# A change to a kernel

A Trainium2 kernel in Tile for eight cores. Each change is traced through the code before it is run; then its result is given, and at the end why.

## The inputs

From the reference program:

~~~python
D_MODEL = 1024
BATCH = 1
SEQ = 512
DEPTH = 1
HEAD_DIM = 64
SWA_HEADS = 8
SWA_KV_HEADS = 2
SWA_WINDOW = 128
SB_HEADS = 8
BLOCK = 128
SWA_Q = SWA_HEADS * HEAD_DIM
SWA_KV = SWA_KV_HEADS * HEAD_DIM
SB_W = SB_HEADS * HEAD_DIM
MIX_WIDTH = SWA_Q + SB_W
IN_COLS = SWA_Q + 2 * SWA_KV + 3 * SB_W
PEER_HEADS = 8
PEER_KEY_DIM = 256
PEER_N_KEYS = 128
PEER_N_EXPERTS = PEER_N_KEYS * PEER_N_KEYS
PEER_TOPK = 16
PEER_BLOCK = 128
DEEPNORM_ALPHA = (2.0 * DEPTH) ** 0.25
DEEPNORM_BETA = (8.0 * DEPTH) ** -0.25
LN_EPS = 1e-5
kernel_name = "hybrid_swa_stickbreak_peer_deepnorm_adaln"
_first_inputs = setup_float32
_narrow_inputs = setup_float32
~~~

The reference program's inputs, by name, type and shape, before any split over the cores:

~~~text
x: bfloat16 [1, 512, 1024]
c: bfloat16 [1, 1024]
w_ada: bfloat16 [1, 1024, 6144]
b_ada: bfloat16 [1, 6144]
w_in: bfloat16 [1, 1024, 2304]
swa_sinks: bfloat16 [1, 8]
group_norm_a: bfloat16 [1, 512]
group_norm_b: bfloat16 [1, 512]
w_out: bfloat16 [1, 1024, 1024]
ln1_g: bfloat16 [1, 1024]
ln1_b: bfloat16 [1, 1024]
peer_w_q: bfloat16 [1, 1024, 2048]
peer_sub_keys: bfloat16 [1, 8, 2, 128, 128]
peer_u: bfloat16 [1, 16384, 1024]
peer_v: bfloat16 [1, 16384, 1024]
ln2_g: bfloat16 [1, 1024]
ln2_b: bfloat16 [1, 1024]
~~~

## The kernel

This version passes the check below. Parts that the changes do not touch are left out, as marked.

~~~python
from contextlib import ExitStack
import ml_dtypes
import numpy as np
import concourse.bass as bass
import concourse.tile as tile
from concourse import mybir
from concourse.masks import make_identity
F32 = mybir.dt.float32
BF = mybir.dt.bfloat16
I32 = mybir.dt.int32
AF = mybir.ActivationFunctionType
OP = mybir.AluOpType
AX = mybir.AxisListType
GROUPS = [list(range(8))]
ALPHA = 2.0 ** 0.25
EPS = 1e-5
NEG = -1e30
def input_shard_spec():
    all8 = ("core_a", "core_b", "hbm")
    return {
        "swa_sinks": (None, all8),
        "c": (None, all8),
        "w_ada": (None, all8, None),
        "peer_w_q": (None, None, all8),
        "peer_sub_keys": (None, all8, None, None, None),
        "peer_u": (None, all8, None),
        "peer_v": (None, all8, None),
    }
def _swa_bias():
    q = np.arange(128)[:, None]
    kk = np.arange(256)[None, :]
    dist = 128 + q - kk
    valid = (dist >= 0) & (dist < 128)
    tabs = []
    for h in range(8):
        slope = 2.0 ** (-(h + 1))
        tabs.append(np.where(valid, -slope * dist, NEG))
    return np.stack(tabs).astype(ml_dtypes.bfloat16)
def _a2a(tc, out, in_, pattern="R p S f -> S p R f", repeat=False, sizes=None):
    kw = dict(repeat=pattern) if repeat else dict(rearrange=pattern)
    with tc.collective(replica_groups=GROUPS, shared_outs=[out], sems=1) as cc:
        (recv,) = cc.sems
        inc = cc.remote_dma_broadcast_einops(out, in_, remote_sem=recv, sizes=sizes, **kw)
        cc.wait_inc(recv, inc, acquire=[out])
def kernel(tc: tile.TileContext, ins: dict, outs: list) -> None:
    nc = tc.nc
    V, S, G, T, SY = nc.vector, nc.scalar, nc.gpsimd, nc.tensor, nc.sync
    ET = mybir.EngineType
    out = outs[0]
    bias_tab = nc.inline_tensor(_swa_bias(), name="swa_bias_tab")
    def after(inst, dep, why):
        tc.add_manual_dep(inst.ins, dep.ins.name,
                          mybir.DependencyInfo(mybir.DependencyClass.Sync, mybir.DependencyReason.DATA), reason=why)
# ... lines 54 to 59 left out
    ):
        E = early_stack.enter_context(tc.sbuf_pool(name="early", bufs=1))
        def ps(shape, dt=F32, name="ps"):
            return PS.tile(shape, dt, name=name, tag="ps")
        def pu(shape, dt=F32, name="pu"):
            return PU.tile(shape, dt, name=name, tag="pu")
        def nosync(inst, dep, why):
            tc.add_manual_dep(inst.ins, dep.ins.name,
                              mybir.DependencyInfo(mybir.DependencyClass.NoSync, mybir.DependencyReason.DATA), reason=why)
        sched = tc.manual_schedule(engines={ET.PE, ET.Activation, ET.DVE, ET.SP})
        sched.__enter__()
        wada1 = E.tile([128, 2048], BF, name="wada1")
        SY.dma_start(out=wada1[:], in_=ins["w_ada"][0][:, 0:2048])
        c_sb = E.tile([128, 1], BF, name="c_sb")
        SY.dma_start(out=c_sb[:], in_=ins["c"][0, :].rearrange("(p k) -> p k", k=1))
        bada = [E.tile([16, 128], BF, name="bada1"), E.tile([32, 128], BF, name="bada2")]
        b_src = ins["b_ada"][0, :].rearrange("(j p) -> j p", p=128)
        SY.dma_start(out=bada[0][:], in_=b_src[0:16, :])
        xall = E.tile([128, 4, 1024], BF, name="xall")
        x_src = ins["x"][0].rearrange("(a p) d -> p a d", p=128)
        for a in range(2):
            SY.dma_start(out=xall[:, a, :], in_=x_src[:, a, :])
        SY.dma_start(out=xall[:, 2, :], in_=x_src[:, 2, :])
        pid = SY.partition_id()
        cs = E.tile([128, 1], BF, name="cs")
        cs_i = S.activation(cs[:], c_sb[:], AF.Silu)
        nosync(S.preload_act_table_set("natural_log_exp_and_others"), cs_i, "one table set from here")
        ident = P.tile([128, 128], BF, name="ident")
        make_identity(nc, ident[:])
        onesm = P.tile([128, 128], BF, name="onesm")
        V.memset(onesm[:], 1.0 / 1024)
        blk1 = P.tile([128, 128], BF, name="blk1")
# ... lines 92 to 94 left out
        epsc = P.tile([128, 1], F32, name="epsc")
        V.memset(epsc[:], EPS)
        negone = E.tile([128, 128], BF, name="negone")
        V.memset(negone[:], -1.0)
        id8 = E.tile([32, 32], BF, name="id8")
        V.tensor_scalar(out=id8[:], in0=ident[0:32, 0:32], scalar1=0.125, scalar2=None, op0=OP.mult)
        is_scale = E.tile([16, 128], BF, name="is_scale")
        V.memset(is_scale[:], 1.0)
        G.affine_select(out=is_scale[:], in_=is_scale[:], pattern=[[0, 128]], compare_op=OP.is_ge,
                        fill=0.0, base=-8, channel_multiplier=1)
        negtri = E.tile([128, 128], BF, name="negtri")
        G.affine_select(out=negtri[:], in_=negone[:], pattern=[[-1, 128]], compare_op=OP.is_ge,
                        fill=0.0, base=0, channel_multiplier=1)
        causal = E.tile([128, 128], BF, name="causal")
# ... lines 109 to 111 left out
        xT = E.tile([128, 8, 512], BF, name="xT")
        def x_transpose(a):
            for kh in range(2):
                px = ps([128, 4, 128], BF, name="px")
                for j in range(4):
                    T.transpose(px[:, j, :], xall[:, a, (4 * kh + j) * 128:(4 * kh + j + 1) * 128], ident[:])
                dst = xT[:, 4 * kh:4 * kh + 4, 128 * a:128 * a + 128]
                if kh == 0:
                    V.tensor_copy(out=dst, in_=px[:])
                else:
                    S.copy(out=dst, in_=px[:])
        def warm(n):
            scr = ps([128, 512], name="scr")
            for _ in range(n):
                T.matmul(scr[:], lhsT=onesm[:], rhs=onesm[:].unsqueeze(1).to_broadcast([128, 4, 128]), start=True, stop=True)
        def ada_mm(wt, n, terms):
            pa = pu([128, n], name="pa")
            for j in range(n):
                T.matmul(pa[:, j:j + 1], lhsT=wt[:, j * 128:(j + 1) * 128], rhs=cs[:], start=(j == 0), stop=False,
                         skip_group_check=True)
            for i, bt in enumerate(terms):
                mm = T.matmul(pa[:], lhsT=bt[:], rhs=id8[0:n, 0:n], start=False,
                              stop=(i == len(terms) - 1), skip_group_check=True)
            return pa, mm
        def ada_gather(pa, n, tag):
            al = P.tile([128, n], F32, name="ada_l" + tag)
            inst = V.tensor_copy(out=al[:], in_=pa[:])
            ag = P.tile([128, 8, n], F32, name="adaG" + tag)
            _a2a(tc, ag[:], al[:], "R p f -> S p R f", repeat=True)
            return inst, ag
        def ada_sum(ag, n, tag):
            ada = P.tile([128, n], F32, name="ada" + tag)
            V.tensor_reduce(out=ada[:], in_=ag[:].rearrange("p r f -> p f r"), axis=AX.X, op=OP.add)
            return ada
        warm(8)
        pa1, ada_mm_i = ada_mm(wada1, 16, [bada[0], is_scale])
        after(SY.dma_start(out=xall[:, 3, :], in_=x_src[:, 3, :]), ada_mm_i, "small exchange first")
        sink_b = E.tile([128, 1], BF, name="sink_b")
        SY.dma_start(out=sink_b[:], in_=ins["swa_sinks"][0:1, :].to_broadcast([128, 1]))
        ada_i, ag1 = ada_gather(pa1, 16, "1")
        x_transpose(0)
        x_transpose(1)
        negid = E.tile([128, 128], BF, name="negid")
        V.tensor_scalar(out=negid[:], in0=ident[:], scalar1=-1.0, scalar2=None, op0=OP.mult)
        selr = E.tile([128, 8, 16], F32, name="selr")
        G.iota(selr[:], pattern=[[-16, 8], [-1, 16]], base=0, channel_multiplier=1, allow_small_or_imprecise_dtypes=True)
        V.tensor_scalar(out=selr[:], in0=selr[:], scalar1=0.0, scalar2=None, op0=OP.is_equal)
        sel = P.tile([128, 16], BF, name="sel")
        with nc.allow_low_precision(reason="0/1 selector"):
# ... lines 161 to 164 left out
        NT = [512 - 128 * kb for kb in range(4)]
# ... lines 166 to 174 left out
        wp = E.tile([128, 8, 6, 64], BF, name="wp")
# ... lines 176 to 179 left out
        for n, off in enumerate(offs):
            d = SY.dma_start(out=wp[:, :, n, :], in_=w_in[:, :, bass.ds(off, 64)])
            after(d, ada_i, "small exchange first")
            if n == 3:
                bias = E.tile([128, 256], BF, name="bias")
                SY.dma_start(out=bias[:], in_=bias_tab[bass.ds(pid, 1), :, :].rearrange("o p k -> (o p) k"))
        uraw = []
        u_src = ins["peer_u"][0].rearrange("(i j) d -> j i d", j=128)
        def load_u():
            il2 = len(uraw)
            if il2 < 5:
                t = E.tile([128, 2, 1024], BF, name="uraw", bufs=5)
            else:
                t = P.tile([128, 2, 1024], BF, name="urawl", tag="urawl", bufs=3)
            uraw.append(t)
            return SY.dma_start(out=t[:], in_=u_src[:, 2 * il2:2 * il2 + 2, :])
        SY.dma_start(out=bada[1][:], in_=b_src[16:48, :])
        wada2 = E.tile([128, 4096], BF, name="wada2")
        SY.dma_start(out=wada2[:], in_=ins["w_ada"][0][:, 2048:6144])
        load_u()
        wo = P.tile([128, 8, 1024], BF, name="wo", tag="wo")
        def load_wo(hf):
            cols = slice(512 * hf, 512 * hf + 512)
            return [SY.dma_start(
                out=wo[64 * ty:64 * ty + 64, :, cols],
                in_=ins["w_out"][0, 512 * ty:512 * ty + 512, cols].rearrange("(h c) d -> c h d", c=64)) for ty in range(2)]
        load_wo(0)
        vecs = E.tile([40, 128], BF, name="vecs")
        for n, nm in enumerate(["ln1_g", "ln1_b", "ln2_g", "ln2_b"]):
            SY.dma_start(out=vecs[8 * n:8 * n + 8, :], in_=ins[nm][0, :].rearrange("(k p) -> k p", p=128))
        ln2r = P.tile([128, 2, 128], BF, name="ln2r")
        gnr = E.tile([8, 128], BF, name="gnr")
        for n, nm in enumerate(["group_norm_a", "group_norm_b"]):
            SY.dma_start(out=gnr[:, 64 * n:64 * n + 64], in_=ins[nm][0, :].rearrange("(h c) -> h c", c=64))
        hT = E.tile([128, 8, 512], BF, name="hT")
        for k in range(8):
# ... lines 216 to 219 left out
                                                   scalar2=ada1[:, k:k + 1], op0=OP.mult, op1=OP.add)
        KO = [0, 1, 2, 3, 4, 5, 6, 7]
        qT = E.tile([128, 512], BF, name="qT")
        kT = E.tile([128, 512], BF, name="kT")
        vv = E.tile([128, 4, 128], BF, name="vv")
        pq = ps([128, 512], name="pq")
        for k in KO:
            T.matmul(pq[:], lhsT=wp[:, k, 0:2, :], rhs=hT[:, k, :], start=(k == KO[0]), stop=(k == KO[7]))
        S.mul(out=qT[:], in_=pq[:], mul=0.125)
        for half in (1, 0):
            pk = ps([128, 256], name="pk")
            for k in KO:
                T.matmul(pk[:], lhsT=wp[:, k, 2:4, :], rhs=hT[:, k, 256 * half:256 * half + 256],
                         start=(k == KO[0]), stop=(k == KO[7]))
            if half:
                S.copy(out=kT[:, 256:512], in_=pk[:])
            else:
                V.tensor_copy(out=kT[:, 0:256], in_=pk[:])
        sink = E.tile([128, 1], F32, name="sink")
        V.tensor_copy(out=sink[:], in_=sink_b[:])
        uT = P.tile([128, 8, 2048], BF, name="uT", tag="uT")
        puts = {}
        def u_block(il, eng, evac=True, pool=pu):
            puts[il] = pool([128, 8, 128], BF, name="put")
            for k in range(8):
                T.transpose(puts[il][:, k, :], uraw[il // 2][:, il % 2, k * 128:(k + 1) * 128], ident[:])
            if evac:
                u_evac(il, eng)
        def u_evac(il, eng):
            put = puts[il]
            dst = uT[:, :, il * 128:(il + 1) * 128]
            if eng is V:
                V.tensor_copy(out=dst, in_=put[:])
            else:
                S.copy(out=dst, in_=put[:])
        def z_scores(kb):
            T.matmul(zt[kb], lhsT=kT[64:128, kb * 128:(kb + 1) * 128], rhs=qT[64:128, kb * 128:512],
                     start=False, stop=True, skip_group_check=True)
        ssb = E.tile([128, 4, 256], F32, name="ssb")
        mx = E.tile([128, 4], F32, name="mx")
        negm = E.tile([128, 4], F32, name="negm")
        den = E.tile([128, 4], F32, name="den")
        es = E.tile([128, 4], F32, name="es")
        pbf = E.tile([128, 4, 256], BF, name="pbf")
        pss = [None, None]
        def swa_scores(half):
            for qq in range(2):
                qb = 2 * half + qq
                k0 = max(0, (qb - 1) * 128)
                o0 = 128 if qb == 0 else 0
                T.matmul(pss[half][:, qq, o0:256], lhsT=qT[0:64, qb * 128:(qb + 1) * 128],
                         rhs=kT[0:64, k0:(qb + 1) * 128], start=False, stop=True, skip_group_check=True)
        def swa_bias(half):
            pss[half] = ps([128, 2, 256], name="pss")
            T.matmul(pss[half][:], lhsT=ident[:], rhs=bias[:].unsqueeze(1).to_broadcast([128, 2, 256]),
                     start=True, stop=False, skip_group_check=True)
        def swa_max(half):
            h2 = slice(2 * half, 2 * half + 2)
            for qb in (2 * half, 2 * half + 1):
                o0 = 128 if qb == 0 else 0
                V.tensor_reduce(out=mx[:, qb:qb + 1], in_=pss[half][:, qb % 2, o0:256], axis=AX.X, op=OP.max)
            V.tensor_scalar(out=negm[:, h2], in0=mx[:, h2], scalar1=sink[:], scalar2=-1.0, op0=OP.max, op1=OP.mult)
        def swa_exp(half):
            h2 = slice(2 * half, 2 * half + 2)
            for qb in (2 * half, 2 * half + 1):
                o0 = 128 if qb == 0 else 0
                S.activation(ssb[:, qb, o0:256], pss[half][:, qb % 2, o0:256], AF.Exp, bias=negm[:, qb:qb + 1],
                             accum_out=den[:, qb:qb + 1])
        def swa_sink(half):
            h2 = slice(2 * half, 2 * half + 2)
            S.activation(es[:, h2], negm[:, h2], AF.Exp, bias=sink[:])
        def swa_norm(half, engs):
            h2 = slice(2 * half, 2 * half + 2)
            V.tensor_tensor(out=den[:, h2], in0=den[:, h2], in1=es[:, h2], op=OP.add)
            V.reciprocal(out=den[:, h2], in_=den[:, h2])
            for qb, eng in zip((2 * half, 2 * half + 1), engs):
                o0 = 128 if qb == 0 else 0
                eng.tensor_scalar(out=pbf[:, qb, o0:256], in0=ssb[:, qb, o0:256], scalar1=den[:, qb:qb + 1],
                                  scalar2=None, op0=OP.mult)
        tab = E.tile([128, 1280], F32, name="tab")
        sph = E.tile([128, 1280], BF, name="sph")
        spl = E.tile([128, 1280], BF, name="spl")
        aT = E.tile([128, 1280], BF, name="aT")
        def softplus_act(g, step):
            kbs, zz, o, n = g
            sl = slice(o, o + n)
            if step == 0:
                S.activation(tab[:, sl], zz[:, 0:n], AF.Abs)
            elif step == 1:
                S.activation(tab[:, sl], tab[:, sl], AF.Exp, scale=-1.0)
            else:
                S.activation(tab[:, sl], tab[:, sl], AF.Ln, bias=1.0)
        def softplus_add(g):
            kbs, zz, o, n = g
            sl = slice(o, o + n)
            V.scalar_tensor_tensor(out=tab[:, sl], in0=zz[:, 0:n], scalar=0.0, in1=tab[:, sl], op0=OP.max, op1=OP.add)
        def softplus_hi(g):
            sl = slice(g[2], g[2] + g[3])
            V.tensor_copy(out=sph[:, sl], in_=tab[:, sl])
        def softplus_lo(g, eng):
            kbs, zz, o, n = g
            sl = slice(o, o + n)
            eng.tensor_tensor(out=spl[:, sl], in0=tab[:, sl], in1=sph[:, sl], op=OP.subtract)
        def accumulate(g):
            for kb in g[0]:
                for kb2 in range(3, kb - 1, -1):
                    c0 = (kb2 - kb) * 128
                    T.matmul(zt[kb][:, c0:NT[kb]], lhsT=(negtri if kb2 == kb else negone)[:],
                             rhs=sph[:, O0[kb2]:O0[kb2] + NT[kb2]], start=False, stop=False, skip_group_check=True)
            for kb in g[0]:
                T.matmul(zt[kb], lhsT=negid[:], rhs=spl[:, O0[kb]:O0[kb] + NT[kb]], start=False, stop=True,
                         skip_group_check=True)
        def attn_exp(g):
            kbs, zz, o, n = g
            S.activation(aT[:, o:o + n], zz[:, 0:n], AF.Exp)
        z_scores(3)
        z_scores(2)
        swa_bias(0)
        z_scores(1)
        swa_scores(0)
        z_scores(0)
        swa_bias(1)
        swa_scores(1)
        gA, gB, gC = groups
        for g, step in ((gA, 0), (gB, 0), (gA, 1), (gB, 1), (gA, 2), (gC, 0), (gB, 2)):
            softplus_act(g, step)
        swa_max(0)
        swa_max(1)
        pa2, _ = ada_mm(wada2, 32, [bada[1]])
        pv = ps([128, 4, 128], name="pv")
        for a in range(4):
            for k in range(8):
                T.matmul(pv[:, a, :], lhsT=hT[:, k, a * 128:(a + 1) * 128], rhs=wp[:, k, 4:6, :],
                         start=(k == 0), stop=(k == 7))
        swa_exp(0)
        swa_sink(0)
        softplus_act(gC, 1)
        softplus_act(gC, 2)
        swa_exp(1)
        swa_sink(1)
        ada2_i, ag2 = ada_gather(pa2, 32, "2")
        after(load_u(), ada2_i, "small exchange first")
        xo = E.tile([64, 1024], BF, name="xo")
        SY.dma_start(out=xo[:], in_=ins["x"][0, bass.ds(h64, 64), :])
        keys = E.tile([128, 2, 128], BF, name="keys")
        SY.dma_start(out=keys[:], in_=ins["peer_sub_keys"][0, 0].rearrange("p n c -> n p c"))
        load_u()
        wqh = P.tile([128, 8, 256], BF, name="wqh")
        wq_src = ins["peer_w_q"][0].rearrange("(k p) e -> p k e", p=128)
        SY.dma_start(out=wqh[:, 0:4, :], in_=wq_src[:, 0:4, :])
        softplus_add(gA)
        softplus_hi(gA)
        softplus_add(gB)
        softplus_hi(gB)
        softplus_lo(gA, G)
        softplus_lo(gB, G)
        accumulate(gA)
        u_block(0, S, evac=False)
        accumulate(gB)
        swa_norm(0, (G, G))
        V.tensor_copy(out=vv[:], in_=pv[:])
        softplus_add(gC)
        softplus_hi(gC)
        ppt = [ps([128, 4, 128], BF, name="ppt"), pu([128, 4, 128], BF, name="ppt")]
        pT = E.tile([128, 8, 128], BF, name="pT")
        def p_transpose(half):
            i0 = 4 * half
            for i in range(i0 + (half == 0), i0 + 4):
                T.transpose(ppt[half][:, i - i0, :], pbf[:, i // 2, (i % 2) * 128:(i % 2 + 1) * 128], ident[:])
        softplus_lo(gC, V)
        warm(1)
        attn_exp(gA)
        accumulate(gC)
        attn_exp(gB)
        swa_norm(1, (V, V))
        p_transpose(0)
        p_transpose(1)
        attn_exp(gC)
        S.copy(out=pT[:, 1:4, :], in_=ppt[0][:, 1:4, :])
        V.tensor_copy(out=pT[:, 4:8, :], in_=ppt[1][:])
        oT = E.tile([128, 512], BF, name="oT")
        po2 = ps([128, 512], name="po2")
        for qb in (3, 2, 1, 0):
            for kb in range(qb, -1, -1):
                c0 = O0[kb] + (qb - kb) * 128
                T.matmul(po2[64:128, qb * 128:(qb + 1) * 128], lhsT=vv[:, kb, 64:128], rhs=aT[:, c0:c0 + 128],
                         start=(kb == qb), stop=(kb == 0))
        po = [ps([128, 256], name="po") for _ in range(2)]
        def swa_pv(half):
            for qb in (2 * half, 2 * half + 1):
                for j in range(2):
                    if qb == 0 and j == 0:
                        continue
                    mm = T.matmul(po[half][0:64, qb % 2 * 128:(qb % 2 + 1) * 128], lhsT=vv[:, qb - 1 + j, 0:64], rhs=pT[:, 2 * qb + j, :],
                                  start=(j == 0 or qb == 0), stop=(j == 1))
            return mm
        swa_pv(0)
        pv_i = swa_pv(1)
        for d in load_wo(1):
            after(d, pv_i, "head exchange first")
        S.copy(out=oT[64:128, :], in_=po2[64:128, :])
        S.copy(out=oT[0:64, 0:256], in_=po[0][0:64, :])
        oT_i = V.tensor_copy(out=oT[0:64, 256:512], in_=po[1][0:64, :])
        u_block(1, S, evac=False)
        u_evac(0, S)
        oG = P.tile([128, 8, 64], BF, name="oG")
        _a2a(tc, oG[:], oT[:].rearrange("p (s t) -> p s t", s=8))
        iota_j = P.tile([128, 128, 8], BF, name="iota_j")
        G.iota(iota_j[:], pattern=[[1, 128], [0, 8]], base=0, channel_multiplier=0, allow_small_or_imprecise_dtypes=True)
        iota_n = P.tile([128, 128], I32, name="iota_n")
        G.iota(iota_n[:], pattern=[[1, 128]], base=0, channel_multiplier=0)
        RECT = [(0, 1, 16), (1, 1, 8), (2, 2, 5), (4, 4, 3), (8, 8, 1)]
        NC_ = sum(a * b for _, a, b in RECT)
        iota_c = P.tile([128, NC_], I32, name="iota_c")
        o = 0
        for r0, a, b in RECT:
            G.iota(iota_c[:, o:o + a * b], pattern=[[16, a], [1, b]], base=16 * r0, channel_multiplier=0)
            o += a * b
        iota_r = P.tile([128, 16, 64], BF, name="iota_r")
        G.iota(iota_r[:], pattern=[[1, 16], [0, 64]], base=0, channel_multiplier=0, allow_small_or_imprecise_dtypes=True)
        for n in range(3):
            after(load_u(), oT_i, "head exchange first")
        after(SY.dma_start(out=wqh[:, 4:8, :], in_=wq_src[:, 4:8, :]), oT_i, "head exchange first")
        vT = P.tile([128, 40], F32, name="vT")
        pvt = ps([128, 40], BF, name="pvt")
        T.transpose(pvt[:, 0:32], vecs[0:32, :], ident[0:32, 0:32])
        T.transpose(pvt[:, 32:40], gnr[:], ident[0:8, 0:8])
        V.tensor_copy(out=vT[:], in_=pvt[:])
        ada2 = ada_sum(ag2, 32, "2")
        s2p = P.tile([128, 8], F32, name="s2p")
        V.tensor_scalar(out=s2p[:], in0=ada2[:, 16:24], scalar1=1.0, scalar2=None, op0=OP.add)
        G2 = P.tile([128, 8], F32, name="G2")
        B2 = P.tile([128, 8], F32, name="B2")
        V.tensor_tensor(out=G2[:], in0=vT[:, 0:8], in1=s2p[:], op=OP.mult)
        V.tensor_tensor(out=B2[:], in0=vT[:, 8:16], in1=s2p[:], op=OP.mult)
        V.tensor_tensor(out=B2[:], in0=B2[:], in1=ada2[:, 8:16], op=OP.add)
        AGB = P.tile([128, 16], F32, name="AGB")
        V.tensor_scalar(out=AGB[:], in0=vT[:, 0:16], scalar1=ALPHA, scalar2=None, op0=OP.mult)
        u_block(2, S, pool=ps, evac=False)
        u_block(3, V, pool=ps, evac=False)
        u_evac(1, S)
        warm(1)
        def bc(ap, n, m):
            return ap.unsqueeze(2).to_broadcast([128, n, m])
        def bm(ap, n, m):
            return ap.unsqueeze(1).to_broadcast([128, n, m])
        sq = P.tile([128, 8, 64], BF, name="sq")
        sq_i = V.tensor_tensor(out=sq[:], in0=oG[:], in1=oG[:], op=OP.mult)
        oGg = P.tile([128, 8, 64], F32, name="oGg", tag="zg")
        V.tensor_tensor(out=oGg[:], in0=oG[:], in1=bc(vT[:, 32:40], 8, 64), op=OP.mult)
        pms = ps([128, 64], name="pms")
        for r in range(8):
            T.matmul(pms[:], lhsT=blk1[:], rhs=sq[:, r, :], start=(r == 0), stop=(r == 7))
        xTa = P.tile([128, 8, 64], F32, name="xTa")
        pxo = ps([128, 8, 64], BF, name="pxo")
        for k in range(8):
            T.transpose(pxo[:, k, :], xo[:, k * 128:(k + 1) * 128], ident[0:64, 0:64])
        g2b = E.tile([128, 8, 128], BF, name="g2b")
        g2b_i = G.tensor_copy(out=g2b[:], in_=ada2[:, 24:32].unsqueeze(2).to_broadcast([128, 8, 128]))
        pgb = ps([128, 8, 128], BF, name="pgb")
        for k in range(8):
            T.transpose(pgb[:, k, :], g2b[:, k, :], ident[:])
        lnb = E.tile([128, 2, 8, 16], BF, name="lnb")
        lnb_i = G.tensor_copy(out=lnb[:], in_=vT[:, 16:32].rearrange("p (n k) -> p n k", n=2).unsqueeze(3).to_broadcast([128, 2, 8, 16]))
        after(g2b_i, sq_i, "head exchange first")
        after(lnb_i, sq_i, "head exchange first")
        pln = ps([128, 2, 128], BF, name="pln")
        for n in range(2):
            T.transpose(pln[:, n, :], lnb[:, n, :, :].rearrange("p k t -> p (k t)"), ident[:])
        g2r = P.tile([128, 1024], BF, name="g2r")
        rst = P.tile([128, 64], F32, name="rst")
        S.activation(rst[:], pms[:], AF.Ln, bias=epsc[:])
        S.activation(rst[:], rst[:], AF.Exp, scale=-0.5)
        u_evac(3, V)
        oN = P.tile([128, 8, 64], BF, name="oN")
        V.tensor_tensor(out=oN[:], in0=oGg[:], in1=bm(rst[:], 8, 64), op=OP.mult)
        V.tensor_copy(out=ln2r[:], in_=pln[:])
        S.mul(out=xTa[:], in_=pxo[:], mul=ALPHA)
        S.copy(out=g2r[:], in_=pgb[:].rearrange("p k d -> p (k d)"))
        u_evac(2, V)
        z1 = P.tile([128, 8, 64], F32, name="z1")
        zz = P.tile([128, 2, 8, 64], BF, name="zz")
        pl = ps([128, 2, 64], name="pl")
        def z_piece(n):
            pm = ps([128, 2, 64], name="pm")
            for j in range(2):
                for r in range(8):
                    T.matmul(pm[:, j, :], lhsT=wo[:, r, (2 * n + j) * 128:(2 * n + j + 1) * 128], rhs=oN[:, r, :],
                             start=(r == 0), stop=(r == 7))
            k2 = slice(2 * n, 2 * n + 2)
            for j in range(2):
                k = 2 * n + j
                V.scalar_tensor_tensor(out=z1[:, k, :], in0=pm[:, j, :], scalar=ada2[:, k:k + 1], in1=xTa[:, k, :],
                                       op0=OP.mult, op1=OP.add)
            S.activation(zz[:, 1, k2, :], z1[:, k2, :], AF.Square)
            if n == 3:
                V.tensor_copy(out=zz[:, 0, k2, :], in_=z1[:, k2, :])
            else:
                S.copy(out=zz[:, 0, k2, :], in_=z1[:, k2, :])
        def z_stats(lo, hi):
            for dk in range(lo, hi):
                T.matmul(pl[:], lhsT=onesm[:], rhs=zz[:, :, dk, :], start=(dk == 0), stop=(dk == 7))
        for n in range(4):
            z_piece(n)
        u_block(4, S, evac=False)
        z_stats(0, 8)
        u_block(5, S, evac=False)
        u_block(6, V, evac=False, pool=ps)
        kyT = P.tile([128, 2, 128], BF, name="kyT")
# ... lines 529 to 531 left out
        u_block(7, S, evac=False, pool=ps)
        for il in (8, 9, 10):
            u_block(il, S, evac=False, pool=ps)
        u_block(11, S, evac=False)
        def rstd(pl, rs, fill=None):
            S.activation(rs, pl[:, 0, :], AF.Square)
            if fill:
                fill()
            V.scalar_tensor_tensor(out=rs, in0=pl[:, 1, :], scalar=EPS, in1=rs, op0=OP.add, op1=OP.subtract)
            S.activation(rs, rs, AF.Ln)
            S.activation(rs, rs, AF.Exp, scale=-0.5)
        rs1 = P.tile([128, 64], F32, name="rs1")
        zg = P.tile([128, 8, 64], F32, name="zg", tag="zg")
        def center(a, b):
            V.tensor_tensor(out=z1[:, a:b, :], in0=z1[:, a:b, :], in1=bm(pl[:, 0, :], b - a, 64), op=OP.subtract)
        def gain(a, b):
            V.tensor_tensor(out=zg[:, a:b, :], in0=z1[:, a:b, :], in1=bc(G2[:, a:b], b - a, 64), op=OP.mult)
        rstd(pl, rs1[:], lambda: center(0, 2))
        gain(0, 2)
        center(2, 8)
        u_evac(4, S)
        u_evac(5, S)
        h2 = P.tile([128, 8, 64], BF, name="h2")
        PIECES = [(0, 2), (2, 5), (5, 8)]
        hG = [P.tile([128, 8, b - a, 64], BF, name=f"hG{n}") for n, (a, b) in enumerate(PIECES)]
        def hG_ap(k):
            n = 0 if k < 2 else 1 if k < 5 else 2
            return hG[n][:, :, k - PIECES[n][0], :]
        def norm(a, b):
            V.tensor_tensor(out=zg[:, a:b, :], in0=zg[:, a:b, :], in1=bm(rs1[:], b - a, 64), op=OP.mult)
        def shift(a, b):
            V.tensor_tensor(out=h2[:, a:b, :], in0=zg[:, a:b, :], in1=bc(B2[:, a:b], b - a, 64), op=OP.add)
        norm(0, 2)
        shift(0, 2)
        gain(2, 8)
        norm(2, 5)
        norm(5, 8)
        shift(2, 5)
        shift(5, 8)
        with tc.collective(replica_groups=GROUPS, shared_outs=[t[:] for t in hG], sems=3) as cc:
            incs = [cc.remote_dma_broadcast_einops(
                hG[n][:].rearrange("p r k t -> p r (k t)"), h2[:, a:b, :].rearrange("p k t -> p (k t)"),
                remote_sem=cc.sems[n], repeat="R p f -> S p R f") for n, (a, b) in enumerate(PIECES)]
            hG_t = cc.last_trigger
            for n in range(3):
                cc.wait_inc(cc.sems[n], incs[n], acquire=[hG[n][:]])
        V.tensor_copy(out=kyT[:], in_=pkt[:])
        u_evac(6, S)
        u_evac(7, V)
        u_evac(8, S)
        u_evac(9, V)
        u_evac(10, S)
        u_evac(11, V)
        selg = P.tile([128, 8, 128], BF, name="selg")
        G.memset(selg[:], 0.0)
        for k in range(8):
            G.tensor_copy(out=selg[:, k, 16 * k:16 * k + 16], in_=sel[:])
        avgt = P.tile([128, 8, 16], F32, name="avgt")
        G.tensor_scalar(out=avgt[:], in0=sel[:].unsqueeze(1).to_broadcast([128, 8, 16]), scalar1=1.0 / 1024, scalar2=None,
                        op0=OP.mult)
        early_stack.close()
        L = late_stack.enter_context(tc.sbuf_pool(name="late", bufs=1, reuse_waits="tile"))
        WK = late_stack.enter_context(tc.sbuf_pool(name="work", bufs=2, reuse_waits="tile"))
        gH = L.tile([128, 16, 512], BF, name="gH")
        q2 = L.tile([128, 2, 4, 8, 16], BF, name="q2")
        pq2 = [ps([128, 512], name="pq2") for _ in range(2)]
        phs = {}
        def Q2(p, n):
            for k in range(*PIECES[n]):
                mm = T.matmul(pq2[p][:], lhsT=wqh[:, k, p * 128:(p + 1) * 128], rhs=hG_ap(k),
                              start=(k == 0), stop=(k == 7))
            return mm
        def H(il, pieces=(0, 1, 2)):
            if 0 in pieces:
                phs[il] = ps([128, 512], name="ph")
            for n in pieces:
                for k in range(*PIECES[n]):
                    T.matmul(phs[il][:], lhsT=uT[:, k, il * 128:(il + 1) * 128], rhs=hG_ap(k),
                             start=(k == 0), stop=(k == 7))
            if 2 in pieces:
                S.activation(gH[:, il, :], phs[il][:], AF.Gelu_apprx_tanh)
        for n in range(2):
            Q2(0, n)
            Q2(1, n)
            H(0, (n,))
            H(1, (n,))
        hG_i = Q2(0, 2)
        for _ in range(2):
            after(load_u(), hG_t, "token exchange first")
        V.tensor_copy(out=q2[:, 0], in_=pq2[0][:].rearrange("c (s b i) -> c b s i", s=8, b=4))
        Q2(1, 2)
        S.copy(out=q2[:, 1], in_=pq2[1][:].rearrange("c (s b i) -> c b s i", s=8, b=4))
        H(0, (2,))
        sP = L.tile([128, 4, 2, 128], F32, name="sP", tag="sP")
        for b2 in range(2):
            psc = ps([128, 4, 128], name="psc")
            for j in range(4):
                T.matmul(psc[:, j, :], lhsT=q2[:, j % 2, 2 * b2 + j // 2, :, :], rhs=kyT[:, j % 2, :],
                         start=True, stop=True)
            V.scalar_tensor_tensor(
                out=sP[:, 2 * b2:2 * b2 + 2, :, :].bitcast(I32).rearrange("p a b n -> p (a b) n"),
                in0=psc[:].bitcast(I32), scalar=-128,
                in1=iota_n[:].unsqueeze(1).to_broadcast([128, 4, 128]), op0=OP.bitwise_and, op1=OP.bitwise_or)
        xr = z1
        after(G.tensor_tensor(out=xr[:], in0=z1[:], in1=bm(rs1[:], 8, 64), op=OP.mult), hG_i, "token exchange first")
        G.tensor_tensor(out=xr[:], in0=xr[:], in1=bc(AGB[:, 0:8], 8, 64), op=OP.mult)
        G.tensor_tensor(out=xr[:], in0=xr[:], in1=bc(AGB[:, 8:16], 8, 64), op=OP.add)
        H(1, (2,))
        vw = L.tile([128, 16, 1024], BF, name="vw")
        v_src = ins["peer_v"][0].rearrange("(i j) d -> j i d", j=128)
        for i4 in range(8):
            d = SY.dma_start(out=vw[:, 2 * i4:2 * i4 + 2, :], in_=v_src[:, 2 * i4:2 * i4 + 2, :])
            after(d, hG_i, "token exchange first")
        u_block(12, S)
        H(2)
        u_block(13, S)
        H(3)
        u_block(14, S)
        top = L.tile([128, 4, 2, 16], F32, name="top")
        HP = [(b, p) for b in range(4) for p in range(2)]
        tmps = L.tile([128, 8, 128], F32, name="mrtmp", tag="oh")
        for b, p in HP:
            V.max(out=top[:, b, p, 0:8], in_=sP[:, b, p, :])
        for b, p in HP:
            V.match_replace(out=tmps[:, 2 * b + p, :], in_to_replace=top[:, b, p, 0:8], in_values=sP[:, b, p, :], imm_value=-3e38)
        for b, p in HP:
            V.max(out=top[:, b, p, 8:16], in_=tmps[:, 2 * b + p, :])
        tI = L.tile([128, 4, 2, 16], I32, name="tI")
        V.tensor_scalar(out=tI[:], in0=top[:].bitcast(I32), scalar1=127, scalar2=None, op0=OP.bitwise_and)
        lx = L.tile([128, 2, 16, 4, 16], BF, name="lx", tag="sP")
        for p in range(2):
            S.copy(out=lx[:, p, :, :, :],
                   in_=tI[:, :, p, :].rearrange("q h r -> q r h").unsqueeze(3).to_broadcast([128, 16, 4, 16]))
        cand = L.tile([128, 4, NC_], F32, name="cand")
        o = 0
        for r0, a, b in RECT:
            V.tensor_tensor(
                out=cand[:, :, o:o + a * b].rearrange("p h (a b) -> p h a b", a=a),
                in0=top[:, :, 0, r0:r0 + a].unsqueeze(3).to_broadcast([128, 4, a, b]),
                in1=top[:, :, 1, 0:b].unsqueeze(2).to_broadcast([128, 4, a, b]), op=OP.add)
            o += a * b
        V.scalar_tensor_tensor(
            out=cand[:].bitcast(I32), in0=cand[:].bitcast(I32),
            scalar=-256, in1=iota_c[:].unsqueeze(1).to_broadcast([128, 4, NC_]), op0=OP.bitwise_and, op1=OP.bitwise_or)
        best = L.tile([128, 4, 16], F32, name="best")
        tm2 = []
        for hq in range(4):
            V.max(out=best[:, hq, 0:8], in_=cand[:, hq, :])
        for hq in range(4):
            tm2.append(WK.tile([128, NC_], F32, name="mrtmp2", bufs=4))
            V.match_replace(out=tm2[hq][:], in_to_replace=best[:, hq, 0:8], in_values=cand[:, hq, :], imm_value=-3e38)
        for hq in range(4):
            V.max(out=best[:, hq, 8:16], in_=tm2[hq][:])
        bs = L.tile([128, 4, 16], F32, name="bs")
        V.tensor_tensor(out=bs[:], in0=best[:], in1=best[:, :, 0:1].to_broadcast([128, 4, 16]), op=OP.subtract)
        S.activation(bs[:], bs[:], AF.Exp)
        ri = L.tile([128, 2, 64], I32, name="ri")
        bI = best[:].bitcast(I32).rearrange("p a k -> p (a k)")
        V.tensor_scalar(out=ri[:, 1, :], in0=bI, scalar1=15, scalar2=None, op0=OP.bitwise_and)
        V.tensor_scalar(out=ri[:, 0, :], in0=bI, scalar1=4, scalar2=15, op0=OP.logical_shift_right, op1=OP.bitwise_and)
        rf = L.tile([128, 2, 64], BF, name="rf")
        V.tensor_copy(out=rf[:], in_=ri[:])
        gi = L.tile([128, 3, 64], BF, name="gi")
        oh = L.tile([128, 2, 16, 64], BF, name="oh", tag="oh")
# ... lines 696 to 698 left out
        V.tensor_tensor(out=oh[:].rearrange("p a b c -> p (a b c)"), in0=oh[:].rearrange("p a b c -> p (a b c)"),
                        in1=lx[:].rearrange("p a b c d -> p (a b c d)"), op=OP.mult)
        for w in (8, 4, 2):
            V.tensor_tensor(out=oh[:, :, 0:w, :], in0=oh[:, :, 0:w, :], in1=oh[:, :, w:2 * w, :], op=OP.add)
        V.tensor_tensor(out=gi[:, 1:3, :], in0=oh[:, :, 0, :], in1=oh[:, :, 1, :], op=OP.add)
        gs = L.tile([128, 4], F32, name="gs")
        V.tensor_reduce(out=gs[:], in_=bs[:], axis=AX.X, op=OP.add)
        V.reciprocal(out=gs[:], in_=gs[:])
        V.tensor_tensor(out=gi[:, 0, :].rearrange("p (a k) -> p a k", a=4), in0=bs[:],
                        in1=gs[:].unsqueeze(2).to_broadcast([128, 4, 16]), op=OP.mult)
# ... lines 709 to 716 left out
        pg = L.tile([64, 8, 3, 16], BF, name="pg")
        V.tensor_copy(out=pg[:].rearrange("q s n i -> q n s i"), in_=pgi[:].rearrange("q n (s i) -> q n s i", s=8))
        gk = L.tile([128, 4, 48], BF, name="gk")
# ... lines 720 to 730 left out
        wr, av = [], []
        wsend = None
        def W8(m, e):
            nonlocal wsend
            te = slice(8 * e, 8 * e + 8)
            A = WK.tile([128, 128, 8], BF, name="A")
            B = WK.tile([128, 128, 8], BF, name="B")
# ... lines 738 to 743 left out
            if e == 0:
                wsend = WK.tile([128, 128, 16], BF, name="wsend")
            for t4 in range(2):
# ... lines 747 to 749 left out
                c0 = 8 * e + 4 * t4
                S.copy(out=wsend[:, :, c0:c0 + 4].rearrange("p i t -> p t i"), in_=pw[:])
            if e == 1:
                wr.append(L.tile([128, 8, 256], BF, name="wr", bufs=2))
                av.append(L.tile([128, 16, 8, 16], BF, name="av", bufs=4))
                _a2a(tc, wr[m][:], wsend[:].rearrange("p (s i) t -> p s (i t)", s=8))
        def AV(m, lo, hi):
            V.tensor_tensor(
                out=av[m][:, lo:hi], in0=wr[m][:].rearrange("p r (i t) -> p i r t", i=16)[:, lo:hi],
                in1=gH[:].rearrange("p i (r t) -> p i r t", r=8)[:, lo:hi, :, 16 * m:16 * m + 16], op=OP.mult)
# ... lines 760 to 773 left out
        def TAIL(m, yr):
# ... lines 775 to 778 left out
            z2 = WK.tile([128, 8, 16], F32, name="z2")
            zs = WK.tile([128, 2, 8, 16], BF, name="zs")
# ... lines 781 to 788 left out
            rs2 = WK.tile([128, 16], F32, name="rs2")
# ... lines 790 to 793 left out
            oF.append(WK.tile([128, 8, 16], BF, name="oF"))
            V.tensor_tensor(out=oF[m][:], in0=z2[:], in1=bc(vT[:, 24:32], 8, 16), op=OP.add)
        oF = []
        rows_ = [P.tile([128, 3, 3, 1024], BF, name="rows", tag="uT")]
        def GATHER(m):
            _a2a(tc, rows_[0][:, 0, m, :].rearrange("p (r f) -> p r f", r=8), oF[m][:].rearrange("p k t -> p (k t)"),
                 "R p f -> S p R f", repeat=True)
        def ORDER(m):
            V.tensor_copy(out=rows_[0][:, 1, m, :].rearrange("p (k r t) -> p k r t", k=8, r=8),
                          in_=rows_[0][:, 0, m, :].rearrange("p (r k t) -> p k r t", k=8, r=8))
        pofs = {}
        def ROWS_T(m, hf):
            pof = pofs[m, hf] = ps([128, 4, 128], BF, name="pof")
            for dk in range(4):
                c0 = (4 * hf + dk) * 128
                T.transpose(pof[:, dk, :], rows_[0][:, 1, m, c0:c0 + 128], ident[:])
        def ROWS_E(m, hf, eng):
            dst = rows_[0][:, 2, m, 512 * hf:512 * hf + 512].rearrange("p (k d) -> p k d", k=4)
            if eng is V:
                V.tensor_copy(out=dst, in_=pofs[m, hf][:])
            else:
                S.copy(out=dst, in_=pofs[m, hf][:])
        def ROWS_D(m):
            return SY.dma_start(out=out[0].rearrange("(r t) d -> r t d", t=64)[:, 16 * m:16 * m + 16, :],
                                in_=rows_[0][:, 2, m, :])
        def LAST_SUM(blocks, stop=False):
            for k in blocks:
                for z in pz:
                    T.matmul(z[:], lhsT=selg[:, k, :], rhs=y3r[k][0][:, y3r[k][1]:y3r[k][1] + 128], start=False,
                             stop=(stop and k == blocks[-1]))
        def LAST():
            st = WK.tile([128, 2], F32, name="st", bufs=1)
# ... lines 826 to 838 left out
            mv = WK.tile([128, 3], F32, name="mv", bufs=1)
# ... lines 840 to 842 left out
            rs3 = WK.tile([128, 1], F32, name="rs3", bufs=1)
# ... lines 844 to 847 left out
            yo = WK.tile([128, 128], BF, name="yo", bufs=1)
            ROWS_E(1, 1, V)
            yo_i = V.scalar_tensor_tensor(out=yo[:], in0=zg3, scalar=rs3[:], in1=ln2r[:, 1, :], op0=OP.mult, op1=OP.add)
            after(ROWS_D(1), yo_i, "last chunk first")
            ROWS_E(2, 0, V)
            ROWS_E(2, 1, S)
            ROWS_D(2)
            fin = P.tile([16, 8, 1024], BF, name="fin", tag="wo")
            _a2a(tc, fin[:], yo[:], "R (k t) d -> S t R (k d)", repeat=True, sizes={"t": 16})
            SY.dma_start(out=out[0].rearrange("(r t) d -> t r d", t=64)[48:64], in_=fin[:])
        tail = iter(())
        xrp = L.tile([128, 2, 8, 16], BF, name="xrp")
        G.tensor_copy(out=xrp[:, 0], in_=xr[:, :, 48:64])
        G.tensor_tensor(out=xrp[:, 1], in0=xr[:, :, 48:64], in1=xrp[:, 0], op=OP.subtract)
        yrs = P.tile([128, 4, 512], BF, name="yrs", tag="urawl", bufs=3)
        for m in range(3):
            yr = []
            for hf in range(2):
                py = ps([128, 512], name="py")
                for il in range(16):
                    T.matmul(py[:], lhsT=av[m][:, il, :, :], rhs=vw[:, il, hf * 512:(hf + 1) * 512],
                             start=(il == 0), stop=(il == 15))
                    if (hf, il) in ((0, 13), (1, 3), (1, 11)):
                        next(tail, None)
                    if (hf, il) == (1, 13) and m > 0:
                        GATHER(m - 1)
                    if (hf, il) == (1, 1) and m > 1:
                        ORDER(m - 2)
                ysend = WK.tile([128, 512], BF, name="ysend")
                S.copy(out=ysend[:], in_=py[:])
                yh = yrs[:, 2 * (m % 2) + hf, :]
                _a2a(tc, yh, ysend[:], "R (S t) d -> S (R t) d", sizes={"t": 16})
                yr.append(yh)
            tail = TAIL(m, yr)
        COLS = [(0, 512), (512, 896), (896, 1024)]
        ys3 = P.tile([128, 2, 1024], BF, name="ys3", tag="urawl", bufs=3)
        yr3t = P.tile([128, 2, 1024], BF, name="yr3t", tag="urawl", bufs=3)
# ... lines 885 to 890 left out
        with tc.collective(replica_groups=GROUPS, shared_outs=[yr3t[:], rows_[0][:, 0, 2, :]], sems=4) as cc:
            for n, (a, b) in enumerate(COLS):
                py = ps([128, 512], name="py")
                for il in range(16):
                    T.matmul(py[:, 0:b - a], lhsT=av[3][:, il, :, :], rhs=vw[:, il, a:b], start=(il == 0), stop=(il == 15))
                    if (n, il) in ((0, 13), (1, 4), (1, 14)):
                        next(tail, None)
                    if (n, il) == (1, 1):
                        ORDER(1)
# ... lines 900 to 918 left out
        LAST()
        sched.__exit__(None, None, None)
~~~

## The check

Each version is built for the chip and then run in the instruction-level simulator with its race detector on. The run must end, and the outputs must be finite and agree with the reference within bounds. A version can fail by a data race, a semaphore race, a deadlock, NaN or inf, wrong values, a read of memory that it has not written, or a refusal by the build. The simulator fills memory that was never written with NaN and refuses most reads of bytes that still belong to an earlier tile. Tile gives a tile its slot at its first write; tiles of one tag take their slots in the order in which the code first writes them, while other ready work may be reordered; a deadlock over slots is found when the kernel is built. The race detector takes semaphore waits and drains, with what follows from them, as order. Queue order serves between TensorE's matmuls and transposes, except in the row-tile case below; on another engine it does not order a compute instruction's write after an earlier compute instruction's read, whatever the distance. It also counts as data races, when nothing orders them, two engines on one PSUM bank and 32-partition quadrant, reads included; two matmuls from different row tiles of one tiling mode into one bank and quadrant; and two Pool instructions in which different Q7 cores both read or both write the same 16 partitions, the cores being counted from each operand's start partition. A wait on an engine's compute instruction covers its earlier compute instructions. Most reads of SBUF or PSUM bytes last written under another tensor's name are refused, padding included.

## Change 1, to the kernel above

~~~diff
--- before.py
+++ after.py
@@ -288,10 +288,11 @@
         def swa_sink(half):
             h2 = slice(2 * half, 2 * half + 2)
             S.activation(es[:, h2], negm[:, h2], AF.Exp, bias=sink[:])
-        def swa_norm(half, engs):
+        def swa_den(half):
             h2 = slice(2 * half, 2 * half + 2)
             V.tensor_tensor(out=den[:, h2], in0=den[:, h2], in1=es[:, h2], op=OP.add)
             V.reciprocal(out=den[:, h2], in_=den[:, h2])
+        def swa_norm(half, engs):
             for qb, eng in zip((2 * half, 2 * half + 1), engs):
                 o0 = 128 if qb == 0 else 0
                 eng.tensor_scalar(out=pbf[:, qb, o0:256], in0=ssb[:, qb, o0:256], scalar1=den[:, qb:qb + 1],
@@ -303,7 +304,10 @@
         def softplus_act(g, step):
             kbs, zz, o, n = g
             sl = slice(o, o + n)
-            if step == 0:
+            if step == 0 and g is gB:
+                V.tensor_scalar(out=tab[:, sl].bitcast(I32), in0=zz[:, 0:n].bitcast(I32), scalar1=0x7FFFFFFF, scalar2=None,
+                                op0=OP.bitwise_and)
+            elif step == 0:
                 S.activation(tab[:, sl], zz[:, 0:n], AF.Abs)
             elif step == 1:
                 S.activation(tab[:, sl], tab[:, sl], AF.Exp, scale=-1.0)
@@ -341,7 +345,7 @@
         swa_bias(1)
         swa_scores(1)
         gA, gB, gC = groups
-        for g, step in ((gA, 0), (gB, 0), (gA, 1), (gB, 1), (gA, 2), (gC, 0), (gB, 2)):
+        for g, step in ((gB, 0), (gA, 0), (gA, 1), (gA, 2), (gC, 0), (gB, 1), (gC, 1), (gB, 2), (gC, 2)):
             softplus_act(g, step)
         swa_max(0)
         swa_max(1)
@@ -353,10 +357,9 @@
                          start=(k == 0), stop=(k == 7))
         swa_exp(0)
         swa_sink(0)
-        softplus_act(gC, 1)
-        softplus_act(gC, 2)
         swa_exp(1)
         swa_sink(1)
+        S.copy(out=vv[:], in_=pv[:])
         ada2_i, ag2 = ada_gather(pa2, 32, "2")
         after(load_u(), ada2_i, "small exchange first")
         xo = E.tile([64, 1024], BF, name="xo")
@@ -366,7 +369,6 @@
         load_u()
         wqh = P.tile([128, 8, 256], BF, name="wqh")
         wq_src = ins["peer_w_q"][0].rearrange("(k p) e -> p k e", p=128)
-        SY.dma_start(out=wqh[:, 0:4, :], in_=wq_src[:, 0:4, :])
         softplus_add(gA)
         softplus_hi(gA)
         softplus_add(gB)
@@ -376,9 +378,9 @@
         accumulate(gA)
         u_block(0, S, evac=False)
         accumulate(gB)
+        softplus_add(gC)
+        swa_den(0)
         swa_norm(0, (G, G))
-        V.tensor_copy(out=vv[:], in_=pv[:])
-        softplus_add(gC)
         softplus_hi(gC)
         ppt = [ps([128, 4, 128], BF, name="ppt"), pu([128, 4, 128], BF, name="ppt")]
         pT = E.tile([128, 8, 128], BF, name="pT")
@@ -391,6 +393,7 @@
         attn_exp(gA)
         accumulate(gC)
         attn_exp(gB)
+        swa_den(1)
         swa_norm(1, (V, V))
         p_transpose(0)
         p_transpose(1)
@@ -439,7 +442,7 @@
         G.iota(iota_r[:], pattern=[[1, 16], [0, 64]], base=0, channel_multiplier=0, allow_small_or_imprecise_dtypes=True)
         for n in range(3):
             after(load_u(), oT_i, "head exchange first")
-        after(SY.dma_start(out=wqh[:, 4:8, :], in_=wq_src[:, 4:8, :]), oT_i, "head exchange first")
+        SY.dma_start(out=wqh[:, 0:5, :], in_=wq_src[:, 0:5, :])
         vT = P.tile([128, 40], F32, name="vT")
         pvt = ps([128, 40], BF, name="pvt")
         T.transpose(pvt[:, 0:32], vecs[0:32, :], ident[0:32, 0:32])
@@ -610,14 +613,15 @@
                              start=(k == 0), stop=(k == 7))
             if 2 in pieces:
                 S.activation(gH[:, il, :], phs[il][:], AF.Gelu_apprx_tanh)
+        after(SY.dma_start(out=wqh[:, 5:8, :], in_=wq_src[:, 5:8, :]), hG_t, "token exchange first")
+        load_u()
+        load_u()
         for n in range(2):
             Q2(0, n)
             Q2(1, n)
             H(0, (n,))
             H(1, (n,))
         hG_i = Q2(0, 2)
-        for _ in range(2):
-            after(load_u(), hG_t, "token exchange first")
         V.tensor_copy(out=q2[:, 0], in_=pq2[0][:].rearrange("c (s b i) -> c b s i", s=8, b=4))
         Q2(1, 2)
         S.copy(out=q2[:, 1], in_=pq2[1][:].rearrange("c (s b i) -> c b s i", s=8, b=4))
~~~

### Trace

**Step 1. Inventory of the diff.**
- Hunk 1: `swa_norm` loses its add and reciprocal, which become `swa_den(half)`. Buffers: `den`, `es`.
- Hunk 2: `softplus_act` at step 0 for `gB` becomes a VectorE `bitwise_and` from PSUM `zz` into `tab`, both viewed as I32.
- Hunk 3: new order of the softplus steps, with `gC` steps 1 and 2 in the list.
- Hunk 4: the two `gC` calls go; `S.copy(out=vv[:], in_=pv[:])` arrives after `swa_sink(1)`.
- Hunk 5: the DMA of `wqh[:, 0:4]` goes.
- Hunk 6: `softplus_add(gC)` moves ahead of `swa_den(0)`; the VectorE copy of `vv` goes.
- Hunk 7: `swa_den(1)` comes before `swa_norm(1, (V, V))`.
- Hunk 8: `wqh[:, 4:8]`, which waited on `oT_i`, becomes `wqh[:, 0:5]` with no added dependency.
- Hunk 9: `wqh[:, 5:8]` after `hG_t`, then two `load_u()`, all now before the Q2/H loop; the old pair after `hG_i` goes.

**Step 2. `swa_den`.** `swa_norm` reads `den[:, qb:qb + 1]`. For half 0 the calls are `swa_den(0)`, `swa_norm(0, (G, G))`; for half 1, `swa_den(1)`, `swa_norm(1, (V, V))`. `h2` is no longer defined in `swa_norm`, and its remaining body uses only `qb`, `o0` and `eng`. Both halves get the add and reciprocal exactly once. `den[:, 0:2]` comes from the `accum_out` of `swa_exp(0)` and `es[:, 0:2]` from `swa_sink(0)`, both traced earlier. The VectorE-to-Pool handoff through `den` is a tracked dependency.

**Step 3. Is the absolute value legal and right?** `tab` is F32 in SBUF and `zz` is read as fp32 PSUM; both bitcasts keep 4 bytes per element, so n columns stay n columns. There is one PSUM input, and the output is in SBUF. A bitwise op on an I32 view of PSUM already stands in the score packing: `in0=psc[:].bitcast(I32)`.
The mask 0x7FFFFFFF clears only the sign bit, which gives |z| exactly. Would the mask survive as an immediate? Rounded to fp32 it would become 2^31, the opposite mask, and the softplus would be wrong. The Trainium skill's page on DVE scalar operands says that in raw-bit mode an immediate is a raw 32-bit pattern and the lane is exact. The value fits int32. The printed masks -128, -256, 127 are small and do not test a rounding, so a little doubt about the builder's encoding remains.

**Step 4. `g is gB`.** `gB` is a local of `kernel`, bound by `gA, gB, gC = groups` before the first `softplus_act` call, so the closure resolves. `gB` at steps 1 and 2 takes the later branches, and `gA` and `gC` at step 0 still take Abs.

**Step 5. Softplus order.** Per group: gA 0, 1, 2; gB 0 (V), 1, 2 (S); gC 0, 1, 2. Each is in sequence and each step occurs once. gC 0 is fifth, gC 1 seventh and gC 2 ninth. All `z_scores` precede. `softplus_add` for each group follows its step 2. V's write to gB's columns of `tab` and S's Exp in place on them form a RAW that Tile orders.

**Step 6. Do V on gB and S on gA meet in one PSUM bank?** The lines that place `zt` and `groups` are left out. If the groups are separate tiles they have separate banks; if they share a tensor, Tile serializes any two engines on one bank within it. PE's earlier `z_scores` and later `accumulate` writes fall under the same tracking. Neither layout leaves an unordered pair.

**Step 7. `vv` on ScalarE.** `pv` is [128, 4, 128] fp32, one bank, written fully by sixteen column-block accumulations across a = 0..3. `S.copy` reads it after they stop and writes all of `vv`, BF in SBUF. The first reader is the `po2` matmul, later in code. The `vv` writer is S alone now.
Can S waiting for `pv` close a cycle? The PE work before it is `ada_mm(wada2, …)` and the hT matmuls. PE may need ps slots freed by `pss[0]` or `pss[1]`, whose last readers are `swa_exp(0)` and `swa_exp(1)`, and both stand before the copy on S. The pu slot for `pa2` depends at most on earlier V work. None needs the copy itself. Then `scr` and `ppt[0]` need slots freed by `swa_exp`, again earlier on S than `attn_exp(gA)`. No cycle.

**Step 8. V queue.** gB abs, swa_max twice, the `pa2` copy, add/hi gA, add/hi gB, add gC, den(0), hi gC, lo gC, den(1), norm(1). add gC needs gC 2 on S; den(0) needs swa_exp(0), later on S but free of V beyond `negm`, which swa_max has written. `accumulate(gC)` needs hi and lo of gC, and those follow. `accumulate(gA)` and `accumulate(gB)` write only their own `zt`, and their add reads precede. Closed.

**Step 9. `wqh` coverage.** The writes are k 0..4 and k 5..7, eight in all. `PIECES` are (0,2), (2,5), (5,8). Q2(·,0) reads k 0, 1; Q2(·,1) reads 2, 3, 4: the first DMA. Q2(·,2) reads 5, 6, 7: the second DMA, traced before `hG_i = Q2(0, 2)`. Had that DMA stayed below `hG_i`, the read would come first; it does not. `wqh` is in P, so closing E does not touch it.

**Step 10. SP order and `uraw`.** Calls to `load_u`: 1 + 1 + 1 + 3 + 2 = 8. Indices 0..4 use the five E slots; 5, 6, 7 use three `urawl` slots, all fresh. `u_block(12)` reads `uraw[6]`, still loaded earlier. The two loads lack an explicit wait, but they write unused slots, so none is needed. `yrs`, `ys3` and `yr3t` keep their place in the tag.
Does SP stall for ever at `hG_t`? The trigger needs `h2`, computed before it from `wo`, `xo` and others whose DMAs are earlier on SP. PE's Q2(0,2) waits for the 5:8 DMA, while that DMA waits only for the trigger and not for PE. The `vw` DMAs waiting on `hG_i` are later on SP. No loop.

**Step 11. Space.** No new tile is added and no shape changes.

**Step 12. Weighing.** No race, missing writer or cycle was found. The riskiest new access is the gB absolute value: its PSUM read is covered by bank tracking, and its mask by the raw-pattern rule for immediates. The wqh split is closed by `wqh[:, 5:8, :]` standing before the Q2 loop. The remaining risk is wrong values if the builder encoded the large mask as a float. The forecast is a pass.

Verdict before the run: it passes the check (chance of passing: 84 in 100).

### Result

The version passed the check.

## Why change 1 passed

A near version read memory that it had not written, or went out of bounds:

~~~text
concourse.bass_interp.WorkerFailure: Worker process crashed during simulation: 1 (exit code 1), 2 (exit code 1), 3 (exit code 1), 4 (exit code 1), 5 (exit code 1), 6 (exit code 1), 7 (exit code 1), 8 (exit code 1)
Worker 1 raised RuntimeError: Attempt to read data for sbuf tensor wqh_457 (id: 59) accessed memory that's uninitialized
(The other workers' errors are in this exception's `raised`, and on stderr.)
~~~

From that version to this one:

~~~diff
--- before.py
+++ after.py
@@ -614,4 +614,7 @@
             if 2 in pieces:
                 S.activation(gH[:, il, :], phs[il][:], AF.Gelu_apprx_tanh)
+        after(SY.dma_start(out=wqh[:, 5:8, :], in_=wq_src[:, 5:8, :]), hG_t, "token exchange first")
+        load_u()
+        load_u()
         for n in range(2):
             Q2(0, n)
@@ -620,7 +623,4 @@
             H(1, (n,))
         hG_i = Q2(0, 2)
-        after(SY.dma_start(out=wqh[:, 5:8, :], in_=wq_src[:, 5:8, :]), hG_t, "token exchange first")
-        load_u()
-        load_u()
         V.tensor_copy(out=q2[:, 0], in_=pq2[0][:].rearrange("c (s b i) -> c b s i", s=8, b=4))
         Q2(1, 2)
~~~

The place most likely to break was the second part of `wqh`. `Q2(p, n)` reads `wqh[:, k, …]` for k in `PIECES[n]`, and `PIECES` is (0, 2), (2, 5), (5, 8). The loop runs n = 0 and 1, so it needs k 0 to 4, which `wqh[:, 0:5, :]` loads much earlier. `hG_i = Q2(0, 2)` then reads k 5, 6 and 7. In this version `wqh[:, 5:8, :]` is issued in code above the loop, so that read has a writer traced before it, and Tile makes the matmul wait for the DMA.

In the near version the same DMA stood below `hG_i = Q2(0, 2)`. Dependencies follow the order of the code, so the matmul had no load of k 5 to 7 to wait for, and the DMA became a write after a read. The message names `wqh_457` as uninitialized, which fits k 5 to 7; it does not name the reading instruction, but in the printed code `Q2(0, 2)` is the only read of k 5 to 7 above that DMA. The rule comes from the code's order together with the message.

The move makes no cycle: the DMA waits on `hG_t`, the trigger, and not on `hG_i`, a matmul that needs the DMA. In the kernel before the change, `wqh[:, 4:8, :]` was issued after `oT_i`, far above `Q2`.

The trace in hindsight. The forecast was right. Step 9 decided it: it matched k 0 to 4 and k 5 to 7 against `PIECES` and saw that the DMA below `hG_i` would be read too early, which is the near version's failure. Step 10 closed the cycle question through `hG_t`. Step 7 miscounts `pv`: its loops make four accumulations, one for each a, of eight matmuls each, not sixteen; the bank is still fully written, so its conclusion stands. The result settles step 3's doubt for the simulator: the mask 0x7FFFFFFF gave values within bounds. The encoding on the chip was not run. Step 6 rested on left-out lines for `zt` and `groups` and argued both layouts; the pass agrees without showing which one holds.

To carry over. When a load is split and its second part is issued later, check piece by piece that each part stands in the code before the first instruction that reads it, and that what the load waits on does not itself need that load.
